# A change to a kernel

A Trainium2 kernel in Tile for eight cores. Each change is traced through the code before it is run; then its result is given, and at the end why.

## The inputs

From the reference program:

~~~python
D_MODEL = 1024
BATCH = 1
SEQ = 256
DEPTH = 4
HEAD_DIM = 64
N_HEADS = D_MODEL // HEAD_DIM
SWA_KV_HEADS = max(1, N_HEADS // 8)
N_MIXERS = 3
SB_BLOCK = 128
MOBA_BLOCK = 256
MOBA_TOPK = 3
MOBA_QCHUNK = 16
SWA_WINDOW = 128
ROPE_THETA = 10000.0
D_FF = -(-8 * D_MODEL // (3 * 256)) * 256
EPS = 1e-6
kernel_name = "hybrid_sb_moba_swa_adaln_trunk"
_drawn_inputs = setup_float32
def setup_float32(seed: int = 0) -> dict:
    key = jax.random.key(0)
    ks = jax.random.split(key, 20)
    d = D_MODEL
    hd = N_HEADS * HEAD_DIM
    n_sb, n_moba, n_swa = (DEPTH + 2) // 3, (DEPTH + 1) // 3, DEPTH // 3
    def nrm(k, shape, scale):
        return jax.random.normal(k, shape, jnp.float32) * scale
    return {
        "x": nrm(ks[0], (BATCH, SEQ, d), 1.0),
        "c": nrm(ks[1], (BATCH, d), 1.0),
        "ada_w": nrm(ks[2], (DEPTH, d, 6 * d), 0.5 * d ** -0.5),
        "ada_b": nrm(ks[3], (DEPTH, 6 * d), 0.02),
        "norm_gain": 1.0 + nrm(ks[4], (DEPTH, 2, d), 0.02),
        "ffn_w_gate": nrm(ks[5], (DEPTH, d, D_FF), d ** -0.5),
        "ffn_w_up": nrm(ks[6], (DEPTH, d, D_FF), d ** -0.5),
        "ffn_w_down": nrm(ks[7], (DEPTH, D_FF, d), D_FF ** -0.5),
        "sb_w_in": nrm(ks[8], (n_sb, d, 3 * hd), d ** -0.5),
        "sb_w_out": nrm(ks[9], (n_sb, hd, d), hd ** -0.5),
        "moba_w_in": nrm(ks[10], (n_moba, d, 3 * hd), d ** -0.5),
        "moba_qk_gain": 1.0 + nrm(ks[11], (n_moba, 2, HEAD_DIM), 0.02),
        "moba_w_out": nrm(ks[12], (n_moba, hd, d), hd ** -0.5),
        "swa_w_in": nrm(ks[13], (n_swa, d, (N_HEADS + 2 * SWA_KV_HEADS) * HEAD_DIM), d ** -0.5),
        "swa_qk_gain": 1.0 + nrm(ks[14], (n_swa, 2, HEAD_DIM), 0.02),
        "swa_sinks": nrm(ks[15], (n_swa, N_HEADS), 0.5),
        "swa_w_out": nrm(ks[16], (n_swa, hd, d), hd ** -0.5),
    }
def setup_float32(seed=0):
    import zlib
    import numpy as np
    out = dict(_drawn_inputs(seed))
    spreads = {}
    factors = {'norm_gain': 4.028, 'moba_qk_gain': 8.0, 'swa_qk_gain': 8.0, 'swa_sinks': 200.0}
    for name, (base, spread) in spreads.items():
        noise = np.random.default_rng([zlib.crc32(name.encode()), seed]).standard_normal(out[name].shape)
        drawn = base * np.exp(spread * noise) if base else spread * noise
        out[name] = __import__('jax').numpy.asarray(drawn.astype(out[name].dtype))
    for name, factor in factors.items():
        out[name] = (out[name] * factor).astype(out[name].dtype)
    return out
def setup_inputs():
    return {k: jnp.asarray(v).astype(jnp.bfloat16) for k, v in setup_float32(0).items()}
~~~

## The kernel

This version passes the check below. Parts that the changes do not touch are left out, as marked.

~~~python
import numpy as np
import concourse.bass as bass
from concourse import mybir
F32 = mybir.dt.float32
F16 = mybir.dt.float16
BF = mybir.dt.bfloat16
I32 = mybir.dt.int32
A = mybir.AluOpType
AF = mybir.ActivationFunctionType
ALL = ("core_a", "core_b", "hbm")
RG = [list(range(8))]
L = 4
EPS = 1e-6
NEG = -1e30
def input_shard_spec():
    return {
        "ada_w": (None, None, ALL),
        "ada_b": (None, ALL),
        "ffn_w_gate": (None, None, ALL),
        "ffn_w_up": (None, None, ALL),
        "ffn_w_down": (None, ALL, None),
        "sb_w_out": (None, ALL, None),
        "moba_w_out": (None, ALL, None),
        "swa_w_out": (None, ALL, None),
        "swa_sinks": (None, ALL),
    }
def _tables():
    p = np.arange(128)
    ident = np.eye(128, dtype=np.float32)
    blk = np.where((p[:, None] // 64) == np.arange(2)[None, :], 1.0 / 64, 0.0).astype(np.float32)
    perm = np.where(p[:, None] == (p[None, :] ^ 32), 1.0, 0.0).astype(np.float32)
    d = p % 64
    inv = (1.0 / (np.float32(10000.0) ** (np.arange(0, 64, 2, dtype=np.float32) / np.float32(64)))).astype(np.float32)
    ang = (np.arange(256, dtype=np.float32)[None, :] * inv[d % 32][:, None]).astype(np.float32)
    cos = np.cos(ang).astype(np.float32)
    sin = (np.sin(ang) * np.where(d < 32, -1.0, 1.0)[:, None]).astype(np.float32)
    first = ident
    second = np.concatenate([perm, cos, sin, blk], 1)
    neg = np.float32(NEG)
    qk_strict = np.where(p[None, :] < p[:, None], 0, neg)
    qk_causal = np.where(p[None, :] <= p[:, None], 0, neg)
    qk_prev = np.where(p[None, :] > p[:, None], 0, neg)
    masks = np.concatenate([qk_strict, qk_prev, qk_causal], 1).astype(np.float32)
    return first, second, masks
def kernel(tc, ins, outs):
    nc = tc.nc
    from contextlib import ExitStack
    with ExitStack() as es:
# ... lines 49 to 62 stand in the diff
        self.const = es.enter_context(tc.sbuf_pool(name="const", bufs=1))
# ... lines 64 to 70 stand in the diff
        self.wg = [None] * L
# ... lines 72 to 78 stand in the diff
        return self.const.tile(shape, dt, name=name)
    def load(self, dst, src, hold):
        if hold:
            self.nc.gpsimd.memset(dst[(slice(0, 1),) + (slice(0, 1),) * (len(dst.shape) - 1)], 0.0)
        self.nc.sync.dma_start(out=dst, in_=src)
    def load_ada(self, l, hold=True, parts=2):
        self.ada[l] = self.adap.tile([128, 8, 768], BF, tag="ada", name=f"ada{l}")
        src = self.ins["ada_w"][l].rearrange("(k p) n -> p k n", p=128)
        n = 8 // parts
        for i in range(parts):
            self.load(self.ada[l][:, n * i : n * i + n, :], src[:, n * i : n * i + n, :], hold)
    def load_qk(self, l, hold=True):
        self.win[l] = self.wpool.tile([128, 8, 384], BF, name=f"win{l}")
        w = self.win[l]
        pid = self.pid
        kind = KIND[l]
        src = self.win_src = self.ins[kind + "_w_in"][l // 3].rearrange("(k p) n -> p k n", p=128)
        self.load(w[:, :, 0:128], src[:, :, bass.ds(pid * 128, 128)], hold)
        if kind == "swa":
            for h in range(2):
                self.load(w[:, :, 128 + 64 * h : 192 + 64 * h], src[:, :, bass.ds(self.gid * 64 + 1024, 64)], hold)
        else:
            self.load(w[:, :, 128:256], src[:, :, bass.ds(pid * 128 + 1024, 128)], hold)
    def load_v(self, l, hold=True):
        w = self.win[l]
        kind = KIND[l]
        src = self.ins[kind + "_w_in"][l // 3].rearrange("(k p) n -> p k n", p=128)
        if kind == "swa":
            for h in range(2):
                self.load(w[:, :, 256 + 64 * h : 320 + 64 * h], src[:, :, bass.ds(self.gid * 64 + 1152, 64)], hold)
        else:
            self.load(w[:, :, 256:384], src[:, :, bass.ds(self.pid * 128 + 2048, 128)], hold)
        self.wo[l] = self.wpool.tile([128, 1024], BF, name=f"wo{l}")
        self.load(self.wo[l][:], self.ins[kind + "_w_out"][l // 3], hold)
    def load_up(self, l, up, hold=True):
        t = (self.wu if up else self.wg)[l] = self.ffn_buf[l % 2][1 if up else 0]
        src = self.ins["ffn_w_up" if up else "ffn_w_gate"][l]
        self.load(t[:, :, 0:352], src.rearrange("(k p) n -> p k n", p=128), hold)
    def load_down(self, l, hold=True):
        t = self.wd[l] = self.ffn_buf[l % 2][2]
        src = self.ins["ffn_w_down"]
        self.load(t[:, 0:2, :], src[l, 0:256, :].rearrange("(k p) n -> p k n", p=128), hold)
        self.load(t[0:96, 2, :], src[l, 256:352, :], hold)
    def setup(self):
        nc, ins, c = self.nc, self.ins, self.c
        first_np, second_np, masks_np = _tables()
        first_d = nc.inline_tensor(first_np, name="tab_first")
        second_d = nc.inline_tensor(second_np, name="tab_second")
        masks_d = nc.inline_tensor(masks_np, name="tab_masks")
        c8 = c([8, 128], BF, "c8")
        nc.sync.dma_start(out=c8[:], in_=ins["c"][0].rearrange("(a b) -> a b", a=8))
        self.ident_t = c([128, 128], F32, "ident")
        nc.sync.dma_start(out=self.ident_t[:], in_=first_d[:, :])
        ident = self.ident = self.ident_t[:]
        self.load_ada(0, hold=False, parts=4)
        adab = c([24, 128], BF, "adab")
        nc.sync.dma_start(out=adab[:], in_=ins["ada_b"][:, :].rearrange("l (j p) -> (l j) p", p=128))
        gain = c([64, 128], BF, "gain")
        nc.sync.dma_start(out=gain[:], in_=ins["norm_gain"][:, :, :].rearrange("l n (c p) -> (l n c) p", p=128))
        xall = self.workp.tile([128, 2, 1024], BF, tag="xall", name="xall")
        nc.sync.dma_start(out=xall[:], in_=ins["x"][0].rearrange("(s p) d -> p s d", p=128))
        self.pid = nc.sync.partition_id()
        self.gid = self.pid // 4
        self.load_qk(0, hold=False)
        self.load_v(0, hold=False)
        masks = self.masks = c([128, 384], BF, "masks")
        nc.gpsimd.dma_start(out=masks[:], in_=masks_d[:, :])
        ident16 = self.ident16 = c([128, 128], F16, "ident16")
        identb = self.identb = c([128, 128], BF, "identb")
        nc.vector.tensor_copy(identb[:], ident)
        nc.vector.tensor_copy(ident16[:], ident)
        onesb = self.onesb = c([128, 128], BF, "onesb")
        nc.vector.memset(onesb[:], 1.0 / 1024)
        ones = c([128, 128], F32, "ones")
        nc.vector.memset(ones[:], 1.0)
        self.zero1 = c([128, 1], F32, "zero1")
        nc.vector.memset(self.zero1[:], 0.0)
        self.sk, self.qz, self.vz = [], [], []
        for s in range(2):
            t = c([128, 2, 128 * (s + 1) + 1], F32, f"sk{s}")
            nc.gpsimd.memset(t[:], 1.0)
            self.sk.append(t)
            t = c([128, 2, 128], F32, f"qz{s}")
            nc.gpsimd.memset(t[:], 0.0)
            self.qz.append(t)
            t = c([128, 2, 192], F16, f"vz{s}")
            nc.gpsimd.memset(t[:], 0.0)
            self.vz.append(t)
        self.kT = c([128, 256], F32, "kT")
        self.ffn_buf = []
        for b in range(2):
            w = [c([128, 8, 384], BF, f"wg{b}"), c([128, 8, 384], BF, f"wu{b}"), c([128, 3, 1024], BF, f"wd{b}")]
# ... lines 171 to 173 left out
            self.ffn_buf.append(w)
        def two(nm, shape, dt):
            return [c(shape, dt, f"{nm}{s}") for s in range(2)]
        self.hgA = two("hgA", [128, 8, 8, 16], F16)
        self.hgF = two("hgF", [128, 8, 8, 16], F16)
        self.rsA = two("rsA", [128, 8, 128], F16)
        self.rsF = two("rsF", [128, 8, 128], F16)
        self.modall = [c([128, 8, 6], F32, f"mod{l}") for l in range(L)]
        self.outg = [t[:].rearrange("p r c t -> p (r c t)").bitcast(BF) for t in self.hgA]
        shared = [t[:] for t in (*self.hgA, *self.hgF, *self.rsA, *self.rsF, *self.modall)]
        self.cc = self.es.enter_context(self.tc.collective(replica_groups=RG, shared_outs=shared, sems=38))
        self.sem_i = 0
        ce = c([8, 128], F32, "ce")
        nc.scalar.activation(ce[:], c8[:], AF.Tanh, scale=0.5)
        nc.vector.tensor_scalar(ce[:], ce[:], 0.5, 0.5, A.mult, A.add)
        nc.vector.tensor_tensor(ce[:], ce[:], c8[:], A.mult)
        pc = self.ps(0, [128, 8], F32, "pc")
        nc.tensor.transpose(pc[:], ce[:], ident[0:8, 0:8])
        cc2 = self.cc2 = c([128, 8, 2], F16, "cc2")
        nc.vector.tensor_copy(cc2[:, :, 0], pc[:])
        nc.vector.tensor_tensor(cc2[:, :, 1], pc[:], cc2[:, :, 0], A.subtract)
        self.mod = [c([128, 6, 8], F32, f"modl{l}") for l in range(L)]
        self.G = [c([128, 2, 8], F32, f"G{l}") for l in range(L)]
        self.mym = [c([128, 6], F32, f"mym{l}") for l in range(L)]
        pm = self.mod_matvec(0)
        pt = self.ps(0, [128, 24], BF, "pt")
        nc.tensor.transpose(pt[:], adab[:], identb[0:24, 0:24])
        self.adabT = c([128, 24], F32, "adabT")
        nc.vector.tensor_copy(self.adabT[:], pt[:])
        pg = self.ps(0, [128, 64], BF, "pg")
        nc.tensor.transpose(pg[:], gain[:], identb[0:64, 0:64])
        self.gainT = c([128, 64], F32, "gainT")
        nc.vector.tensor_copy(self.gainT[:], pg[:])
        self.mod_send(0, pm)
        xin = self.xin = c([32, 1024], BF, "xin")
        self.load(xin[0:16, :], ins["x"][0, bass.ds(self.pid * 16, 16), :], True)
        nc.sync.dma_start(out=xin[16:32, :], in_=ins["x"][0, bass.ds(self.pid * 16 + 128, 16), :])
        self.load_up(0, False)
        self.load_up(0, True)
        self.load_down(0)
        second = c([128, 642], F32, "second")
        nc.sync.dma_start(out=second[:], in_=second_d[:, :])
        self.perm = second[:, 0:128]
        self.cosT = second[:, 128:384]
        self.sinT = second[:, 384:640]
        self.blk = second[:, 640:642]
        gr = self.gr = c([8, 128], BF, "gr")
        for a, nm in enumerate(("moba_qk_gain", "swa_qk_gain")):
            for h in range(2):
                nc.sync.dma_start(out=gr[4 * a : 4 * a + 2, 64 * h : 64 * h + 64], in_=ins[nm][0])
                for u in range(2):
                    nc.sync.dma_start(
                        out=gr[4 * a + 2 : 4 * a + 4, 64 * h + 32 * u : 64 * h + 32 * u + 32],
                        in_=ins[nm][0, :, 32 - 32 * u : 64 - 32 * u],
                    )
        sinkb = c([128, 2], BF, "sinkb")
        nc.sync.dma_start(out=sinkb[:], in_=ins["swa_sinks"][:, :].to_broadcast([128, 2]))
        self.nsink = c([128, 2], F32, "nsink")
        self.sinkb = sinkb
        self.load_ada(1)
        junk = self.workp.tile([128, 1024], BF, tag="junk", name="junk")
        ssq = c([128, 2], F32, "ssq")
        for s in range(2):
            nc.scalar.activation(junk[:], xall[:, s, :], AF.Square, scale=1.0 / 32, accum_out=ssq[:, s : s + 1])
        r2 = c([128, 2], F32, "r2")
        for _ in self.rsqrt("x", ssq[:], 2, "rq", [(r2[:], lambda t: t[:])]):
            pass
        xs = self.xs = self.workp.tile([128, 2, 8, 128], F32, tag="xs", name="xs")
        for s in range(2):
            rd = self.work(s, [128, 128], F32, "rd")
            nc.vector.tensor_scalar(rd[:], ident, r2[:, s : s + 1], None, A.mult)
            prb = self.ps(s, [128, 128], F32, "prb")
            nc.tensor.matmul(prb[:], lhsT=ones[:], rhs=rd[:], start=True, stop=True)
            rb = self.work(s, [128, 128], F32, "rb")
            nc.scalar.copy(rb[:], prb[:])
            pxt = self.ps(s, [128, 8, 128], BF, "pxt")
            for i in range(8):
                nc.tensor.transpose(pxt[:, i, :], xall[:, s, 128 * i : 128 * i + 128], identb[:])
            nc.vector.tensor_tensor(xs[:, s], pxt[:], rb[:].unsqueeze(1).to_broadcast([128, 8, 128]), A.mult)
        self.mod_finish(0)
    def own_tokens(self):
        nc = self.nc
        self.xo = [self.c([128, 128], F32, f"xo{s}") for s in range(2)]
        pxt = self.ps(0, [128, 8, 32], BF, "pxo")
        for i in range(8):
            nc.tensor.transpose(pxt[:, i, :], self.xin[:, 128 * i : 128 * i + 128], self.identb[0:32, 0:32])
        for s in range(2):
            nc.vector.tensor_copy(
                self.xo[s][:].rearrange("p (c t) -> p c t", c=8), pxt[:, :, 16 * s : 16 * s + 16]
            )
    def rope_setup(self):
        nc = self.nc
        pgr = self.ps(1, [128, 8], BF, "pgr")
        nc.tensor.transpose(pgr[:], self.gr[:], self.identb[0:8, 0:8])
        gT = self.c([128, 8], F32, "gT")
        nc.vector.tensor_copy(gT[:], pgr[:])
        self.rope = {}
        for a, kind in enumerate(("moba", "swa")):
            rc = self.c([128, 2, 256], F32, f"rc{a}")
            rs_ = self.c([128, 2, 256], F32, f"rs{a}")
            for i in range(2):
                sc = 0.125 if i == 0 else 1.0
                nc.gpsimd.tensor_scalar(rc[:, i, :], self.cosT, gT[:, 4 * a + i : 4 * a + i + 1], sc, A.mult, A.mult)
                nc.gpsimd.tensor_scalar(rs_[:, i, :], self.sinT, gT[:, 4 * a + 2 + i : 4 * a + 3 + i], sc, A.mult, A.mult)
            self.rope[kind] = (rc, rs_)
        nc.vector.tensor_scalar(self.nsink[:], self.sinkb[:], -1.0, None, A.mult)
    def exchange(self, dst, src, **kw):
        sem = self.cc.sems[self.sem_i]
        self.sem_i += 1
# ... lines 283 to 293 stand in the diff
        dst = self.mym[l][:]
        self.nc.vector.tensor_tensor(dst, pm[:, :, 0], self.adabT[:, 6 * l : 6 * l + 6], A.add)
        self.nc.vector.tensor_tensor(dst, dst, pm[:, :, 1], A.add)
        self.exchange(self.modall[l][:], dst, repeat="R p j -> S p R j")
    def mod_finish(self, l):
        nc, mod = self.nc, self.mod[l]
        src = self.modall[l][:].rearrange("p r j -> p (r j)").rearrange("p (v c) -> p v c", c=8)
        for n in range(2):
            nc.vector.scalar_tensor_tensor(
                self.G[l][:, n, :], src[:, 3 * n + 1, :], 1.0,
                self.gainT[:, 16 * l + 8 * n : 16 * l + 8 * n + 8], A.add, A.mult,
            )
        nc.vector.tensor_copy(mod[:], src)
        nc.vector.tensor_scalar(mod[:, 5, :], mod[:, 5, :], 0.5, None, A.mult)
    def rsqrt(self, s, ms, n, nm, outs):
        nc = self.nc
# ... lines 310 to 330 stand in the diff
    def norm_send(self, l, n, s, dst):
        nc = self.nc
# ... lines 333 to 580 stand in the diff
                    dst, lhsT=self.wd[l][:, k, 128 * c : 128 * c + 128], rhs=act[:, 128 * k : 128 * k + 128],
# ... lines 582 to 616 stand in the diff
            pf = self.ps(s, [16, 512], F32, "pf")
            for i in range(4):
                j = 4 * b + i
                nc.tensor.transpose(pf[:, 128 * i : 128 * i + 128], self.xo[s][:, 16 * j : 16 * j + 16], self.ident)
            if b:
                nc.scalar.copy(o16[:, 512 * b : 512 * b + 512], pf[:])
            else:
                nc.vector.tensor_copy(o16[:, 512 * b : 512 * b + 512], pf[:])
        self.exchange(self.outg[s], o16[:], repeat="R p f -> S (R p) f")
        nc.sync.dma_start(out=self.out[0, 128 * s : 128 * s + 128, :], in_=self.outg[s])
    def run(self):
# ... lines 628 to 631 stand in the diff
~~~

## The check

Each version is built for the chip and then run in the instruction-level simulator with its race detector on. The run must end, and the outputs must be finite and agree with the reference within bounds. A version can fail by a data race, a semaphore race, a deadlock, NaN or inf, wrong values, a read of memory that it has not written, or a refusal by the build. The simulator fills memory that was never written with NaN and refuses most reads of bytes that still belong to an earlier tile. Tile gives a tile its slot at its first write; tiles of one tag take their slots in the order in which the code first writes them, while other ready work may be reordered; a deadlock over slots is found when the kernel is built.

## Change 1, to the kernel above

~~~diff
--- before.py
+++ after.py
@@ -49,14 +49,33 @@
         Trunk(tc, nc, ins, outs[0], es).run()
 SKEW = 1.4
 KIND = ["sb", "moba", "swa", "sb"]
-def interleave(*gens):
-    clock = [(t, i, g) for i, (t, g) in enumerate(gens)]
-    while clock:
-        t, i, g = min(clock, key=lambda e: e[:2])
-        clock.remove((t, i, g))
-        dt = next(g, None)
-        if dt is not None:
-            clock.append((t + dt, i, g))
+def op(engine, us, then=0.15, chain=True, need=None):
+    return engine, us, then, chain, need
+def schedule(streams, fill, marks):
+    free = {}
+    live = [[0.0, i, g, next(g)] for i, g in enumerate(streams)]
+    while live:
+        ready = [e for e in live if e[3][4] is None or e[3][4] in marks]
+        e = min(ready, key=lambda e: (max(e[0], free.get(e[3][0], 0.0), marks.get(e[3][4], 0.0)), e[1]))
+        engine, us, then, chain, need = e[3]
+        e[0] = max(e[0], marks.get(need, 0.0))
+        idle = free.get(engine, 0.0)
+        start = max(e[0], idle)
+        if engine == "P" and start - idle > FILL_MIN:
+            fill(int((start - idle - FILL_SLACK) / FILL_US))
+        free[engine] = start + us
+        if chain:
+            e[0] = start + us + then
+        e[3] = next(e[2], None)
+        while isinstance(e[3], str):
+            marks[e[3]] = e[0]
+            e[3] = next(e[2], None)
+        if e[3] is None:
+            live.remove(e)
+FILL_US = 0.2
+FILL_MIN = 1.2
+FILL_SLACK = 0.8
+KIND = ["sb", "moba", "swa", "sb"]
 class Trunk:
     def __init__(self, tc, nc, ins, out, es):
         self.tc, self.nc, self.ins, self.out, self.es = tc, nc, ins, out, es
@@ -64,7 +83,9 @@
         self.wpool = es.enter_context(tc.sbuf_pool(name="wpool", bufs=1))
         self.adap = es.enter_context(tc.sbuf_pool(name="adap", bufs=2))
         self.workp = es.enter_context(tc.sbuf_pool(name="work", bufs=1))
-        self.psum = es.enter_context(tc.psum_pool(name="psum", bufs=4))
+        self.psum = [es.enter_context(tc.psum_pool(name=f"psum{s}", bufs=4 - s)) for s in range(2)]
+        mpool = es.enter_context(tc.psum_pool(name="mpsum", bufs=1))
+        self.misc = mpool.tile([128, 512], F32, name="misc")
         self.ada = [None] * L
         self.win = [None] * L
         self.wo = [None] * L
@@ -72,7 +93,7 @@
         self.wu = [None] * L
         self.wd = [None] * L
     def ps(self, s, shape, dt, name):
-        return self.psum.tile(shape, dt, tag=f"ps{s}", name=name)
+        return self.psum[s].tile(shape, dt, tag=f"ps{s}", name=name)
     def work(self, s, shape, dt, name):
         return self.workp.tile(shape, dt, tag=f"{name}{s}", name=name)
     def c(self, shape, dt, name):
@@ -283,11 +304,11 @@
         inc = self.cc.remote_dma_broadcast_einops(dst, src, remote_sem=sem, **kw)
         self.cc.wait_inc(sem, inc, acquire=[dst])
     def mod_matvec(self, l):
-        pm = self.ps(1, [128, 6, 2], F32, "pm")
+        pm = self.misc[:, 424:436].rearrange("p (j u) -> p j u", u=2)
         for j in range(6):
             for k in range(8):
                 self.nc.tensor.matmul(
-                    pm[:, j, :], lhsT=self.ada[l][:, k, 128 * j : 128 * j + 128], rhs=self.cc2[:, k, :], start=k == 0, stop=k == 7
+                    pm[:, j, :], lhsT=self.ada[l][:, k, 128 * j : 128 * j + 128], rhs=self.cc2[:, k, :], start=k == 0, stop=k == 7, skip_group_check=True
                 )
         return pm
     def mod_send(self, l, pm):
@@ -310,21 +331,23 @@
         a = self.work(s, [128, n], F32, nm + "a")
         y = self.work(s, [128, n], F32, nm + "y")
         t = self.work(s, [128, n], F32, nm + "t")
+        yield op("D", 0.08, 0.12)
         nc.vector.tensor_scalar(a[:], ms, EPS, 0.5, A.add, A.mult)
-        yield 0.2
+        yield op("D", 0.08, 0.12)
         nc.vector.tensor_scalar(
             y[:].bitcast(I32), a[:].bitcast(I32), -0.5, float(0x5F3759DF - (1 << 22)), A.mult, A.add
         )
         for i in range(2):
-            yield 0.2
+            yield op("D", 0.08, 0.12)
             nc.vector.tensor_tensor(t[:], y[:], y[:], A.mult)
-            yield 0.2
+            yield op("D", 0.08, 0.12)
             nc.vector.tensor_tensor(t[:], t[:], a[:], A.mult)
-            yield 0.2
             if i == 0:
+                yield op("D", 0.08, 0.12)
                 nc.vector.scalar_tensor_tensor(y[:], t[:], 1.5, y[:], A.subtract, A.mult)
             else:
                 for o, f in outs:
+                    yield op("D", 0.08 if n == 16 else 0.2, 0.12, o is outs[0][0])
                     nc.vector.scalar_tensor_tensor(o, f(t), 1.5, f(y), A.subtract, A.mult)
     def bc_t(self, ap8):
         return ap8.unsqueeze(2).to_broadcast([128, 8, 16])
@@ -333,248 +356,276 @@
         x = self.xo[s]
         x3 = x[:].rearrange("p (c t) -> p c t", c=8)
         sq = self.work(s, [128, 128], BF, "sq")
+        xg = self.work(s, [128, 8, 16], F32, "xg")
+        yield op("G", 0.36, 0.1, False, f"mod{l}" if l and n == 0 else None)
+        nc.gpsimd.tensor_tensor(xg[:], x3, self.bc_t(self.G[l][:, n, :]), A.mult)
+        yield op("A", 0.2)
         nc.scalar.activation(sq[:], x[:], AF.Square)
-        xg = self.work(s, [128, 8, 16], F32, "xg")
-        nc.gpsimd.tensor_tensor(xg[:], x3, self.bc_t(self.G[l][:, n, :]), A.mult)
-        yield 0.35
-        pms = self.ps(s, [128, 16], F32, "pms")
+        yield op("P", 0.2, 0.2)
+        pms = self.misc[:, 384 + 16 * s : 400 + 16 * s]
         for i in range(8):
-            nc.tensor.matmul(pms[:], lhsT=self.onesb[:], rhs=sq[:, 16 * i : 16 * i + 16], start=i == 0, stop=i == 7)
-        yield 0.4
+            nc.tensor.matmul(pms, lhsT=self.onesb[:], rhs=sq[:, 16 * i : 16 * i + 16], start=i == 0, stop=i == 7, skip_group_check=True)
         rst = self.work(s, [128, 16], F32, "rst")
-        yield from self.rsqrt(s, pms[:], 16, "rq", [(rst[:], lambda t: t[:])])
-        yield 0.2
+        yield from self.rsqrt(s, pms, 16, "rq", [(rst[:], lambda t: t[:])])
+        yield op("D", 0.2)
         nc.vector.tensor_tensor(xg[:], xg[:], rst[:].unsqueeze(1).to_broadcast([128, 8, 16]), A.mult)
-        yield 0.33
         h16 = self.work(s, [128, 8, 16], F16, "h16")
+        yield op("D", 0.2)
         nc.vector.tensor_tensor(h16[:], xg[:], self.bc_t(self.mod[l][:, 3 * n, :]), A.add)
+        yield op("G", 0.35, 1.3)
         self.exchange(dst[:], h16[:], repeat="R p c t -> S p R c t")
-        yield 1.7
     def residual(self, l, n, s, rs):
         nc = self.nc
         pr = self.ps(s, [128, 128], F32, "pr")
+        yield op("P", 0.5, 0.2, need="own" if s else None)
         for r in range(8):
             nc.tensor.matmul(pr[:], lhsT=self.ident16[:], rhs=rs[:, r, :], start=r == 0, stop=r == 7)
-        yield 0.8
         t = self.work(s, [128, 8, 16], F32, "rt")
+        yield op("D", 0.2)
         nc.vector.tensor_tensor(
             t[:], pr[:].rearrange("p (c t) -> p c t", c=8), self.bc_t(self.mod[l][:, 3 * n + 2, :]), A.mult
         )
-        yield 0.33
+        yield op("D", 0.2)
         nc.vector.tensor_tensor(self.xo[s][:], self.xo[s][:], t[:].rearrange("p c t -> p (c t)"), A.add)
-        yield 0.33
-    def send_partial(self, s, mms, dst):
+    def send_partial(self, s, mms, dst, mark):
         nc = self.nc
         y16 = self.work(s, [128, 8, 8, 16], F16, "y16")
         py = [self.ps(s, [128, 4, 128], F32, "py") for _ in range(2)]
         n = len(mms)
         for k in range(n):
             for b in range(2):
+                yield op("P", 0.26, 0.2 if k == n - 1 else 0.0, b == 0 or k < n - 1)
                 for i in range(4):
                     mms[k](4 * b + i, py[b][:, i, :], k == 0 and i == 0, k == n - 1)
         for b in range(2):
             o = y16[:, :, 4 * b : 4 * b + 4, :].rearrange("p S c t -> p c S t")
             i_ = py[b][:].rearrange("p c (S t) -> p c S t", S=8)
             if b == 0:
+                yield op("A", 0.48, 0.2, False)
                 nc.scalar.copy(o, i_)
             else:
+                yield op("D", 0.6)
                 nc.vector.tensor_copy(o, i_)
+        if mark:
+            yield mark
+        yield op("G", 0.35, 1.3)
         self.exchange(dst[:], y16[:].rearrange("p S c t -> p S (c t)"), rearrange="R p S f -> S p R f")
-    def qkv(self, l, s):
+    def qkv(self, l, s, pq):
         nc, w = self.nc, self.win[l]
-        pq = self.ps(s, [128, 3, 128], F32, "pq")
         if l:
             for i in range(3):
+                yield op("P", 0.5, 0.2 if i == 1 else 0.0, i < 2)
                 for j in range(8):
                     nc.tensor.matmul(
                         pq[:, i, :], lhsT=w[:, j, 128 * i : 128 * i + 128], rhs=self.hgA[s][:, :, j, :], start=j == 0, stop=j == 7
                     )
-            return pq
+            return
         hi = self.work(s, [128, 8, 128], F16, "hi")
         lo = self.work(s, [128, 8, 128], F16, "lo")
         h32 = self.work(s, [128, 8, 128], F32, "h32")
         G, sh = self.G[0], self.mod[0]
         for j in range(8):
+            yield op("A", 0.2, 0.0, False)
             nc.scalar.activation(hi[:, j, :], self.xs[:, s, j, :], AF.Identity, scale=G[:, 0, j : j + 1], bias=sh[:, 0, j : j + 1])
+            yield op("D", 0.13, 0.0)
             nc.vector.tensor_scalar(
                 h32[:, j, :], self.xs[:, s, j, :], G[:, 0, j : j + 1], sh[:, 0, j : j + 1], A.mult, A.add
             )
-        for j in range(0, 8, 2):
-            nc.vector.tensor_tensor(lo[:, j : j + 2], h32[:, j : j + 2], hi[:, j : j + 2], A.subtract)
+            if j % 2:
+                yield op("D", 0.33, 0.0)
+                nc.vector.tensor_tensor(lo[:, j - 1 : j + 1], h32[:, j - 1 : j + 1], hi[:, j - 1 : j + 1], A.subtract)
+        for i in range(2):
+            yield op("P", 1.0, 0.2 if i == 1 else 0.0)
+            for j in range(8):
+                nc.tensor.matmul(
+                    pq[:, i, :], lhsT=w[:, j, 128 * i : 128 * i + 128], rhs=hi[:, j, :], start=j == 0, stop=False,
+                )
+            for j in range(8):
+                nc.tensor.matmul(
+                    pq[:, i, :], lhsT=w[:, j, 128 * i : 128 * i + 128], rhs=lo[:, j, :], start=False, stop=j == 7,
+                )
+        yield op("P", 0.5, 0.0, False)
         for j in range(8):
-            for i in range(3):
-                nc.tensor.matmul(
-                    pq[:, i, :], lhsT=w[:, j, 128 * i : 128 * i + 128], rhs=hi[:, j, :],
-                    start=j == 0 and i == 0, stop=j == 7 and i == 2, skip_group_check=True,
-                )
-        for j in range(8):
-            for i in range(2):
-                nc.tensor.matmul(
-                    pq[:, i, :], lhsT=w[:, j, 128 * i : 128 * i + 128], rhs=lo[:, j, :],
-                    start=False, stop=j == 7, skip_group_check=True,
-                )
-        return pq
-    def put_v_copy(self, pq, s):
+            nc.tensor.matmul(pq[:, 2, :], lhsT=w[:, j, 256:384], rhs=hi[:, j, :], start=j == 0, stop=j == 7)
+    def put_v(self, pq, s):
+        nc = self.nc
         v16 = self.work(s, [128, 128], F16, "v16")
-        self.nc.scalar.copy(v16[:], pq[:, 2, :])
-        return v16
-    def put_v(self, v16, s):
-        nc = self.nc
+        yield op("A", 0.16, 0.0, False)
+        nc.scalar.copy(v16[:], pq[:, 2, :])
         pv = self.ps(s, [128, 128], F16, "pv")
+        yield op("P", 0.06, 0.0, False)
         nc.tensor.transpose(pv[:], v16[:], self.ident16[:])
+        yield op("A", 0.16, 0.0, False)
         nc.scalar.copy(self.vz[s][:, :, 0:64], pv[:].rearrange("p (h d) -> p h d", h=2))
     def weigh_values(self, l, s, p16, diag):
         nc = self.nc
         nb = s + 1
         pa = self.ps(s, [128, 2, nb, 128], F32, "pa")
+        yield op("P", 0.13 * nb, 0.2)
         for h in range(2):
             for b in range(nb):
                 nc.tensor.matmul(pa[:, h, b, :], lhsT=p16[:, h, 128 * b : 128 * b + 128], rhs=diag[h], start=True, stop=True)
         a16 = self.work(s, [128, 2, nb, 128], F16, "a16")
+        yield op("A", 0.26 if s == 0 else 0.48, 0.2)
         nc.scalar.copy(a16[:], pa[:])
-        yield 0.9
         po = self.ps(s, [128, 128], F32, "po")
         terms = [(b, h) for b in range(nb) for h in range(2)]
+        yield op("P", 0.13 * nb, 0.2, need=f"v{l}0")
         for i, (b, h) in enumerate(terms):
             v = self.vz[b][:].rearrange("p a b -> p (a b)")[:, 128 * h : 128 * h + 128]
             nc.tensor.matmul(po[:], lhsT=v, rhs=a16[:, h, b, :], start=i == 0, stop=i == len(terms) - 1)
-        yield 0.4
         o16 = self.work(s, [128, 128], F16, "o16")
+        yield op("A", 0.16, 0.2)
         nc.scalar.copy(o16[:], po[:])
-        yield 0.4
         def mm(c, dst, start, stop):
             nc.tensor.matmul(dst, lhsT=self.wo[l][:, 128 * c : 128 * c + 128], rhs=o16[:], start=start, stop=stop, skip_group_check=True)
-        self.send_partial(s, [mm], self.rsA[s])
-        yield 3.2
+        yield from self.send_partial(s, [mm], self.rsA[s], f"wo{l}" if s == 0 else None)
     def attn_sb(self, l, s):
         nc, qz, kT = self.nc, self.qz[s], self.kT
-        pq = self.qkv(l, s)
-        yield 1.5 if l else 3.0
-        for h in range(2):
+        pq = self.ps(s, [128, 3, 128], F32, "pq")
+        yield from self.qkv(l, s, pq)
+        yield op("D", 0.2, 0.15, False)
+        nc.vector.tensor_copy(kT[:, 128 * s : 128 * s + 128], pq[:, 1, :])
+        for h in range(2):
+            yield op("A", 0.16, 0.15)
             nc.scalar.mul(qz[64 * h : 64 * h + 64, h, :], pq[64 * h : 64 * h + 64, 0, :], 0.125)
-        nc.vector.tensor_copy(kT[:, 128 * s : 128 * s + 128], pq[:, 1, :])
-        v16 = self.put_v_copy(pq, s)
-        yield 0.5
         nk = 128 * (s + 1)
         pz = self.ps(s, [128, 2, nk], F32, "pz")
-        for h in range(2):
+        if s == 0:
+            yield f"kv{l}"
+        for h in range(2):
+            yield op("P", 0.35 * (s + 1), 0.2 * h, need=f"kv{l}" if s else None)
             nc.tensor.matmul(pz[:, h, :], lhsT=qz[:, h, :], rhs=kT[:, 0:nk], start=h == 0, stop=False, skip_group_check=True)
             nc.tensor.matmul(pz[:, h, nk - 128 : nk], lhsT=self.identb[:], rhs=self.masks[:, 0:128], start=False, stop=True, skip_group_check=True)
-        self.put_v(v16, s)
-        yield 0.6
         keep = self.work(s, [128, 2, nk], F32, "e")
         p16 = self.work(s, [128, 2, nk], F16, "p16")
         sk = self.sk[s]
         for h in range(2):
+            yield op("A", 0.17 if s == 0 else 0.27, 0.15, h == 0)
             nc.scalar.activation(keep[:, h, :], pz[:, h, :], AF.Tanh, scale=0.5)
-            yield 0.3
+        yield from self.put_v(pq, s)
+        yield f"v{l}{s}"
+        for h in range(2):
+            yield op("D", 0.14 if s == 0 else 0.2, 0.13)
             nc.vector.tensor_scalar(keep[:, h, :], keep[:, h, :], -0.5, 0.5, A.mult, A.add)
+        for h in range(2):
+            yield op("D", 0.33 if s == 0 else 0.6, 0.0)
             nc.vector.tensor_tensor_scan(
                 sk[:, h, 0:nk][:, ::-1], keep[:, h, :][:, ::-1], self.zero1[:].to_broadcast([128, nk]),
                 1.0, A.mult, A.add,
             )
+        for h in range(2):
+            yield op("D", 0.2 if s == 0 else 0.33, 0.13)
             nc.vector.tensor_tensor(p16[:, h, :], sk[:, h, 1 : nk + 1], sk[:, h, 0:nk], A.subtract)
-            yield 0.9 if s == 0 else 1.4
         yield from self.weigh_values(l, s, p16, [self.ident16[:]] * 2)
     def attn_soft(self, l, s):
         nc, qz, kT = self.nc, self.qz[s], self.kT
         swa = KIND[l] == "swa"
-        ropec, ropes = self.rope[KIND[l]]
-        pq = self.qkv(l, s)
-        yield 1.3
+        tk = slice(128 * s, 128 * s + 128)
+        pq = self.ps(s, [128, 3, 128], F32, "pq")
+        yield from self.qkv(l, s, pq)
         sq2 = self.work(s, [128, 2, 128], F32, "sq2")
+        yield op("A", 0.26, 0.15, need="rope")
         nc.scalar.activation(sq2[:], pq[:, 0:2, :], AF.Square)
         raw = self.work(s, [128, 2, 128], F32, "raw")
+        yield op("A", 0.26, 0.15, False)
         nc.scalar.copy(raw[:], pq[:, 0:2, :])
-        v16 = self.put_v_copy(pq, s)
-        yield 0.3
-        pss = self.ps(s, [128, 4], F32, "pss")
+        pss = self.misc[:, 416 + 4 * s : 420 + 4 * s]
+        yield op("P", 0.25, 0.2)
         for i in range(2):
             nc.tensor.matmul(pss[:, 2 * i : 2 * i + 2], lhsT=sq2[:, i, :], rhs=self.blk, start=True, stop=True, skip_group_check=True)
+        ropec, ropes = self.rope[KIND[l]]
+        t1 = self.work(s, [128, 2, 128], F32, "t1")
+        yield op("G", 0.68, 0.1, False)
+        nc.gpsimd.tensor_tensor(t1[:], raw[:], ropec[:, :, tk], A.mult)
         prm = self.ps(s, [128, 2, 128], F32, "prm")
+        yield op("P", 0.55, 0.2, False)
         nc.tensor.matmul(prm[:], lhsT=self.perm, rhs=raw[:], start=True, stop=True)
-        self.put_v(v16, s)
-        tk = slice(128 * s, 128 * s + 128)
-        t1 = self.work(s, [128, 2, 128], F32, "t1")
-        nc.gpsimd.tensor_tensor(t1[:], raw[:], ropec[:, :, tk], A.mult)
-        yield 0.4
         t2 = self.work(s, [128, 2, 128], F32, "t2")
         rq = self.work(s, [128, 2], F32, "rq2")
         rk = self.work(s, [128, 2, 64], F32, "rk")
         steps = self.rsqrt(
-            s, pss[:], 4, "r4",
+            s, pss, 4, "r4",
             [(rk[:], lambda t: t[:, 2:4].unsqueeze(2).to_broadcast([128, 2, 64])), (rq[:], lambda t: t[:, 0:2])],
         )
-        for i, dt in enumerate(steps):
-            if i == 3:
+        for i, o in enumerate(steps):
+            if i == 4:
+                yield op("D", 0.33, 0.13, False)
                 nc.vector.tensor_tensor(t2[:], prm[:], ropes[:, :, tk], A.mult)
-            if i == 4:
+            if i == 6:
+                yield op("G", 0.41, 0.13, False)
                 nc.gpsimd.tensor_tensor(t1[:, 1, :], t1[:, 1, :], t2[:, 1, :], A.add)
-            if i in (4, 5):
-                h = i - 4
-                hp = slice(64 * h, 64 * h + 64)
-                nc.vector.tensor_tensor(qz[hp, h, :], t1[hp, 0, :], t2[hp, 0, :], A.add)
-            yield dt
-        yield 0.4
+            yield o
+        yield from self.put_v(pq, s)
+        yield f"v{l}{s}"
         prk = self.ps(s, [128, 128], F32, "prk")
+        yield op("P", 0.27, 0.2)
         nc.tensor.matmul(prk[:], lhsT=rk[:].rearrange("p h d -> p (h d)"), rhs=self.ident, start=True, stop=True)
-        yield 0.5
+        for h in range(2):
+            hp = slice(64 * h, 64 * h + 64)
+            yield op("D", 0.2, 0.13, False)
+            nc.vector.tensor_tensor(qz[hp, h, :], t1[hp, 0, :], t2[hp, 0, :], A.add)
+        yield op("D", 0.2, 0.2)
         nc.vector.tensor_tensor(kT[:, tk], t1[:, 1, :], prk[:], A.mult)
-        yield 0.35
         nk = 128 * (s + 1)
         pz = self.ps(s, [128, 2, nk], F32, "pz")
-        for h in range(2):
+        if s == 0:
+            yield f"kv{l}"
+        for h in range(2):
+            yield op("P", 0.35 * (s + 1), 0.2 * h, need=f"kv{l}" if s else None)
             nc.tensor.matmul(pz[:, h, :], lhsT=qz[:, h, :], rhs=kT[:, 0:nk], start=h == 0, stop=False, skip_group_check=True)
             if s == 1 and swa:
                 nc.tensor.matmul(pz[:, h, :], lhsT=self.identb[:], rhs=self.masks[:, 128:384], start=False, stop=True, skip_group_check=True)
             else:
                 nc.tensor.matmul(pz[:, h, nk - 128 : nk], lhsT=self.identb[:], rhs=self.masks[:, 256:384], start=False, stop=True, skip_group_check=True)
-        yield 0.9 if s == 0 else 1.4
         m = self.work(s, [128, 2], F32, "m")
         nm = self.work(s, [128, 2], F32, "nm")
+        yield op("D", 0.33 if s == 0 else 0.6)
         nc.vector.tensor_reduce(m[:], pz[:], mybir.AxisListType.X, A.max)
-        yield 0.4 if s == 0 else 0.7
+        yield op("D", 0.08)
         nc.vector.scalar_tensor_tensor(nm[:], m[:], -1.0, rq[:], A.mult, A.mult)
-        yield 0.2
         if swa:
+            yield op("D", 0.08)
             nc.vector.tensor_tensor(nm[:], nm[:], self.nsink[:], A.min)
-            yield 0.2
         e = self.work(s, [128, 2, nk], F16, "p16")
         sm = self.work(s, [128, 2], F32, "sm")
         for h in range(2):
+            yield op("A", 0.44 if s == 0 else 0.54, 0.1 * h)
             nc.scalar.activation(e[:, h, :], pz[:, h, :], AF.Exp, scale=rq[:, h : h + 1], bias=nm[:, h : h + 1], accum_out=sm[:, h : h + 1])
         if swa:
             es_ = self.work(s, [128, 2], F32, "es")
+            yield op("D", 0.08, 0.1, False)
             nc.vector.tensor_tensor(es_[:], nm[:], self.nsink[:], A.subtract)
+            yield op("A", 0.1, 0.15)
             nc.scalar.activation(es_[:], es_[:], AF.Exp)
-            yield 1.0
+            yield op("D", 0.08)
             nc.vector.tensor_tensor(sm[:], sm[:], es_[:], A.add)
-            yield 0.2
-        else:
-            yield 1.0
+        yield op("D", 0.08)
         nc.vector.reciprocal(sm[:], sm[:])
-        yield 0.2
         dg = self.work(s, [128, 2, 128], F16, "dg")
         for h in range(2):
+            yield op("D", 0.16, 0.15 * h)
             nc.vector.tensor_scalar(dg[:, h, :], self.ident16[:], sm[:, h : h + 1], None, A.mult)
-        yield 0.4
         yield from self.weigh_values(l, s, e, [dg[:, 0, :], dg[:, 1, :]])
     def ffn(self, l, s):
         nc, h = self.nc, self.hgF[s]
-        pgt = self.ps(s, [128, 384], F32, "pgt")
-        pup = self.ps(s, [128, 384], F32, "pup")
+        pgu = [self.ps(s, [128, 2, 2, 128], F32, "pgu"), self.ps(s, [128, 1, 2, 128], F32, "pgu")]
         act = self.work(s, [128, 384], F16, "act")
         e = self.work(s, [128, 384], F32, "fe")
         for i in range(3):
             f = slice(128 * i, 128 * i + 128)
-            for w, p in ((self.wg[l], pgt), (self.wu[l], pup)):
+            pg, pu = (pgu[i // 2][:, i % 2, u, :] for u in range(2))
+            for w, p in ((self.wg[l], pg), (self.wu[l], pu)):
+                yield op("P", 0.51, 0.0)
                 for j in range(8):
-                    nc.tensor.matmul(p[:, f], lhsT=w[:, j, f], rhs=h[:, :, j, :], start=j == 0, stop=j == 7)
-            nc.scalar.activation(e[:, f], pgt[:, f], AF.Tanh, scale=0.5)
-            nc.vector.scalar_tensor_tensor(e[:, f], e[:, f], 1.0, pgt[:, f], A.add, A.mult)
-            nc.vector.tensor_tensor(act[:, f], e[:, f], pup[:, f], A.mult)
-            yield 0.9
-        yield 0.6
+                    nc.tensor.matmul(p, lhsT=w[:, j, f], rhs=h[:, :, j, :], start=j == 0, stop=j == 7, skip_group_check=True)
+            tail = i == 2
+            yield op("A", 0.16, 0.15, tail)
+            nc.scalar.activation(e[:, f], pg, AF.Tanh, scale=0.5)
+            yield op("D", 0.2, 0.13, tail)
+            nc.vector.scalar_tensor_tensor(e[:, f], e[:, f], 1.0, pg, A.add, A.mult)
+            yield op("D", 0.2, 0.15, tail)
+            nc.vector.tensor_tensor(act[:, f], e[:, f], pu, A.mult)
         def mm(k):
             def one(c, dst, start, stop):
                 nc.tensor.matmul(
@@ -582,35 +633,50 @@
                     start=start, stop=stop, skip_group_check=True,
                 )
             return one
-        self.send_partial(s, [mm(k) for k in range(3)], self.rsF[s])
-        yield 3.6
+        yield from self.send_partial(s, [mm(k) for k in range(3)], self.rsF[s], f"ffn{l}" if s == 0 else None)
+    def modulation(self):
+        for l in range(1, L):
+            yield op("P", 1.3, need=f"wo{l - 1}")
+            pm = self.mod_matvec(l)
+            yield op("D", 0.3, 0.15)
+            self.mod_send(l, pm)
+            yield op("D", 0.4, need=f"ffn{l - 1}")
+            self.mod_finish(l)
+            yield f"mod{l}"
     def stream(self, s):
         for l in range(L):
             last = l == L - 1
             if l:
                 yield from self.norm_send(l, 0, s, self.hgA[s])
                 if s:
+                    yield op("G", 0.2, 0.0, False)
                     self.load_down(l)
                     if not last:
                         self.load_ada(l + 1)
             yield from (self.attn_sb(l, s) if KIND[l] == "sb" else self.attn_soft(l, s))
             if s and not last:
+                yield op("G", 0.15, 0.0, False, need=f"wo{l}")
                 self.load_qk(l + 1)
-                self.mod_send(l + 1, self.mod_matvec(l + 1))
             if l == 0 and s == 0:
+                yield op("P", 0.2, 0.0, False)
                 self.own_tokens()
+                yield "own"
             yield from self.residual(l, 0, s, self.rsA[s])
             yield from self.norm_send(l, 1, s, self.hgF[s])
             if s and not last:
+                yield op("G", 0.2, 0.0, False)
                 self.load_v(l + 1)
                 self.load_up(l + 1, False)
                 if l == 0:
+                    yield op("G", 3.0, 0.0, False)
                     self.rope_setup()
-                self.mod_finish(l + 1)
+                    yield "rope"
             yield from self.ffn(l, s)
             if s and not last:
+                yield op("G", 0.1, 0.0, False)
                 self.load_up(l + 1, True)
             yield from self.residual(l, 1, s, self.rsF[s])
+        yield op("P", 1.0, 0.0)
         nc = self.nc
         o16 = self.work(s, [16, 1024], BF, "y16")
         for b in range(2):
@@ -628,4 +694,9 @@
         E = mybir.EngineType
         with self.tc.manual_schedule(engines={E.PE, E.Activation, E.DVE, E.Pool, E.SP}):
             self.setup()
-            interleave((0.0, self.stream(0)), (SKEW, self.stream(1)))
+            schedule([self.stream(0), self.stream(1), self.modulation()], self.fill, {})
+    def fill(self, n):
+        for _ in range(n):
+            self.nc.tensor.matmul(
+                self.misc[:, 0:384], lhsT=self.identb[:], rhs=self.masks[:, 0:384], start=True, stop=True, skip_group_check=True
+            )
~~~

### Trace

1. Hunks in order.
 - `interleave` becomes `op`/`schedule`, a build-time list scheduler with `marks`; `KIND` is defined twice with the same value.
 - PSUM: one pool of 4 with two tags becomes `psum0` (4), `psum1` (3) and `misc` (1 bank, [128,512] F32).
 - `mod_matvec` writes `misc[:, 424:436]`.
 - `rsqrt` yields before each operation.
 - `norm_send` uses `misc[:, 384+16s:400+16s]`; the xg product moves first.
 - `residual`, `send_partial`, `qkv`, `put_v` and `weigh_values` become op generators; layer 0 of `qkv` is regrouped by i.
 - `attn_sb` and `attn_soft` are reordered; pss goes to `misc[:, 416+4s:420+4s]`.
 - `ffn` uses two pgu tiles.
 - `modulation` is a third stream; `fill` writes `misc[:, 0:384]`.

2. PSUM space. Banks: 4 + 3 + 1 = 8, of 8. Largest tiles: py 4·128·4 = 2048 bytes, pgu 2·2·128·4 = 2048, pa at s=1 2·2·128·4 = 2048, pz at s=1 2·256·4 = 2048, pf 512·4 = 2048, pxt 8·128·2 = 2048. Each fits one bank. The misc columns 0–383, 384–415, 416–423 and 424–435 are disjoint and end below 512.

3. Can one group in misc clear another's written-bits in mid-sum? The Trainium skill's PSUM page says a starting matmul clears the bits, not the data, of the whole bank. The pms group is eight matmuls with no yield between them; mod_matvec's 48 have none; each pss matmul is start and stop; each fill matmul too. `schedule` calls `fill` before `next(e[2], None)`, so it falls between such blocks. Under `manual_schedule` with PE listed, the PE order is taken as the emission order. Every group in misc is therefore whole, and finished sums keep their data when later bits are cleared.

4. Does PE writing misc collide with DVE reading it? DVE reads pms in `nc.vector.tensor_scalar(a[:], ms, EPS, 0.5, ...)`, pss likewise, and pm in `mod_send`, while a fill may follow on PE. On the chip, different columns of one bank still collide. Tile serializes same-bank accesses of two engines within a tensor, and misc is one tile, so the fill waits for the earlier DVE read. The cost is time only. The same rule covers pgu, where PE writes i=1 while ACT and DVE read i=0.

5. Bits in the other banks. Layer-0 qkv: i=0 has hi (start at j=0) then lo (stop at j=7), then i=1, then i=2; groups no longer overlap. pz: h=0 starts, h=1 has start False onto cleared bits and overwrites; another stream's matmul between them goes to another bank. py: each bank starts only at k=0, i=0, and the three other quarters meet cleared bits. pgu: six groups, one after another.

6. Does the tag with three slots deadlock at s=1?
 - attn_sb: pq, pz, pv take all three; pq's last read (`v16`) is emitted before pv's write. pa needs a slot after that, and pq's is free.
 - attn_soft: pq, prm, pv; t2 reads prm at i=4 of the rsqrt steps, before `put_v`; prk and pz need slots after that, and pq's and prm's are free.
 - weigh_values: pa is read by a16 before po; then po, py, py, with po read before py is written.
 - ffn: pgu, pgu, py, py; the first pgu's readers (i=0, 1) are emitted before the first py write.
 Each wait points backward in emission order, so no cycle forms. Work tags with one buffer behave alike within a stream.

7. Can `ready` be empty in `schedule`? Stream 0 needs rope (stream 1, layer 0), mod{l} (modulation) and its own v{l}0. Stream 1 needs kv{l}, v{l}0, wo{l} (all from stream 0), own, mod{l} and its own rope. Modulation needs wo{l-1} and ffn{l-1}, both yielded by stream 0 before its own need of mod{l}. Rope comes after stream 1's layer-0 norm_send, which needs only layer-0 marks. No cycle. `next(g)` first returns a tuple in all three streams; marks are strings consumed by the inner while, and the closing "mod3" is followed by None and removal.

8. Order by estimate rather than by mark. `self.win[l+1]` is set by stream 1 after its attention; stream 0 reads it at `qkv(l+1)`, after residual (1.7), norm (about 4.5), ffn (about 8), residual and norm: near 20 µs of model time. The v part, from `load_v(l+1)` after stream 1's norm, leaves about 14 µs. `ada[l]` for l=2, 3 is loaded at the end of stream 1's first norm of layer l-1, and modulation reads it at wo{l-1}, about 11 µs after stream 0's norm. Stream 1's lag starts near 3 to 5 µs from layer-0 contention, is held at layer 1 by rope, and grows by one or two per layer. The minimum-start choice keeps emission near time order, so these margins hold, though no mark closes the ada one.

9. vz[0] and kT[:, 0:128] are rewritten by stream 0 at layer l+1; stream 1 must have emitted its layer-l reads. Stream 1's `load_qk(l+1)` follows its attention, and stream 0's write needs that tile, so the order follows from step 8.

10. Reordered soft code. rsqrt step indices: 0 a, 1 y, 2 and 3 t, 4 y, 5 and 6 t, 7 rk, 8 rq. t2 is emitted before step 4, the t1 addition before step 6; qz and kT follow. rq is written before nm and Exp. The `self.rope` lookup follows the op with need="rope". `nsink` is set before that mark as well. xo[1] is gated by need="own".

11. Exchanges. Count: 4 modulation + 4 layers × 2 streams × 4 = 32, + 2 outputs = 38, equal to `sems=38`. All cores run one emission order, so every send precedes its waits. Is a remote overwrite of hgA[s] ordered? The peer's next send needs rsA, hgF and rsF from this core, and rsA[s] depends on q, k and v of this read, including vz[s]. modall has one buffer per layer. Does mod_finish stall DVE for ever? Its send is emitted earlier in the same stream.

12. Operands. Pool touches only SBUF (xg, t1, rope). Each DVE instruction has at most one PSUM input: pg with e, pu with e, prk with t1, pm with adabT. Fill operands identb and masks are written in setup; 0 × -1e30 stays finite, and that region is never read.

13. Weighing. Nothing found fails. The riskiest new access is the shared misc bank, closed by whole groups between yields and by Tile's same-bank serialization within a tile; the residual doubt is the estimate-driven emission of `load_ada` against `mod_matvec`. The forecast is a pass.

Verdict before the run: it passes the check (chance of passing: 80 in 100).

### Result

The version passed the check.

## Why change 1 passed

A near version read memory that it had not written, or went out of bounds:

~~~text
concourse.bass_interp.WorkerFailure: Worker process crashed during simulation: 2 (exit code 1), 4 (exit code 1), 5 (exit code 1), 6 (exit code 1), 7 (exit code 1), 8 (exit code 1)
Worker 2 raised RuntimeError: Attempt to read data for sbuf tensor G3_209 (id: 54) accessed memory that's uninitialized
(The other workers' errors are in this exception's `raised`, and on stderr.)
~~~

From that version to this one (the hunks that bear on the fault; 11 others are left out):

~~~diff
--- before.py
+++ after.py
@@ -50,12 +50,14 @@
 SKEW = 1.4
 KIND = ["sb", "moba", "swa", "sb"]
-def op(engine, us, then=0.15, chain=True):
-    return engine, us, then, chain
-def schedule(streams, fill):
+def op(engine, us, then=0.15, chain=True, need=None):
+    return engine, us, then, chain, need
+def schedule(streams, fill, marks):
     free = {}
     live = [[0.0, i, g, next(g)] for i, g in enumerate(streams)]
     while live:
-        e = min(live, key=lambda e: (max(e[0], free.get(e[3][0], 0.0)), e[1]))
-        engine, us, then, chain = e[3]
+        ready = [e for e in live if e[3][4] is None or e[3][4] in marks]
+        e = min(ready, key=lambda e: (max(e[0], free.get(e[3][0], 0.0), marks.get(e[3][4], 0.0)), e[1]))
+        engine, us, then, chain, need = e[3]
+        e[0] = max(e[0], marks.get(need, 0.0))
         idle = free.get(engine, 0.0)
         start = max(e[0], idle)
@@ -66,4 +68,7 @@
             e[0] = start + us + then
         e[3] = next(e[2], None)
+        while isinstance(e[3], str):
+            marks[e[3]] = e[0]
+            e[3] = next(e[2], None)
         if e[3] is None:
             live.remove(e)
@@ -353,5 +358,5 @@
         sq = self.work(s, [128, 128], BF, "sq")
         xg = self.work(s, [128, 8, 16], F32, "xg")
-        yield op("G", 0.36, 0.1, False)
+        yield op("G", 0.36, 0.1, False, f"mod{l}" if l and n == 0 else None)
         nc.gpsimd.tensor_tensor(xg[:], x3, self.bc_t(self.G[l][:, n, :]), A.mult)
         yield op("A", 0.2)
@@ -621,5 +634,14 @@
                 )
             return one
-        yield from self.send_partial(s, [mm(k) for k in range(3)], self.rsF[s])
+        yield from self.send_partial(s, [mm(k) for k in range(3)], self.rsF[s], f"ffn{l}" if s == 0 else None)
+    def modulation(self):
+        for l in range(1, L):
+            yield op("P", 1.3, need=f"wo{l - 1}")
+            pm = self.mod_matvec(l)
+            yield op("D", 0.3, 0.15)
+            self.mod_send(l, pm)
+            yield op("D", 0.4, need=f"ffn{l - 1}")
+            self.mod_finish(l)
+            yield f"mod{l}"
     def stream(self, s):
         for l in range(L):
@@ -634,13 +656,10 @@
             yield from (self.attn_sb(l, s) if KIND[l] == "sb" else self.attn_soft(l, s))
             if s and not last:
-                yield op("G", 0.15, 0.0, False)
+                yield op("G", 0.15, 0.0, False, need=f"wo{l}")
                 self.load_qk(l + 1)
-                yield op("P", 1.3, 0.0, False)
-                pm = self.mod_matvec(l + 1)
-                yield op("D", 0.25, 0.0, False)
-                self.mod_send(l + 1, pm)
             if l == 0 and s == 0:
                 yield op("P", 0.2, 0.0, False)
                 self.own_tokens()
+                yield "own"
             yield from self.residual(l, 0, s, self.rsA[s])
             yield from self.norm_send(l, 1, s, self.hgF[s])
@@ -652,6 +671,5 @@
                     yield op("G", 3.0, 0.0, False)
                     self.rope_setup()
-                yield op("D", 0.4, 0.0, False)
-                self.mod_finish(l + 1)
+                    yield "rope"
             yield from self.ffn(l, s)
             if s and not last:
@@ -677,5 +695,5 @@
         with self.tc.manual_schedule(engines={E.PE, E.Activation, E.DVE, E.Pool, E.SP}):
             self.setup()
-            schedule([self.stream(0), self.stream(1)], self.fill)
+            schedule([self.stream(0), self.stream(1), self.modulation()], self.fill, {})
     def fill(self, n):
         for _ in range(n):
~~~

The order in which the generators are drained is the emission order, and `schedule` picks it from estimated times. It could break most easily at `nc.gpsimd.tensor_tensor(xg[:], x3, self.bc_t(self.G[l][:, n, :]), A.mult)`: `G[l]` is written only by `mod_finish(l)`, which another generator emits.

In the near version stream 1 called `self.mod_finish(l + 1)` behind `op("D", 0.4, 0.0, False)`, and stream 0's read carried no condition. Stream 1 reads `G3` only after its own `mod_finish(3)`, so the early reader was stream 0, running ahead at layer 3. A read emitted before any write has no producer to wait for; the message reports the memory of `G3_209` as uninitialized, which fits.

The passing version holds because the xg op carries `f"mod{l}" if l and n == 0 else None`, `ready` skips an op whose mark is absent, and `modulation` yields `f"mod{l}"` only after `self.mod_finish(l)`. Layer 0 is finished in `setup`, and the n = 1 read follows n = 0 in its stream. The marks close no circle: `wo{l - 1}` and `ffn{l - 1}` come from stream 0 before it needs `mod{l}`. The rule comes from the code and the message.

On a chip. No chip run of this version is shown, and a pass in the simulator leaves that open.

The trace in hindsight. The outcome was reached mainly by other reasons. Step 7 cites the need for mod{l}, but only to ask whether `ready` empties; no step asks whether `G[l]` is written before xg reads it, and step 13 names misc as the riskiest access.

Step 8: "residual (1.7)" is false; 0.5 + 0.2 + 0.2 + 0.15 + 0.2 + 0.15 = 1.4. The total near 20 survives.

Step 11's "4 layers × 2 streams × 4 = 32" is false as well: `stream` calls `norm_send(l, 0, ...)` only under `if l:`, so layer 0 has three exchanges per stream. The printed code makes 4 + 30 + 2 = 36, which fits in `sems=38` without equalling it.

Step 8's stream lag is a guess, and step 9 rests on step 8. The pass settles, for this schedule in the simulator, that the unmarked `load_ada`, `load_qk` and `load_v` came early enough; no mark secures `load_ada`.

To carry over. When a build-time scheduler orders generators by estimated time, check for every buffer written in one generator and read in another that a mark yielded after the write gates the first read; an estimated margin is not an order.
